# A change to a kernel

A Trainium2 kernel in raw Bass. Each change is traced through the code before it is run; then its result is given, and at the end why.

## The inputs

From the reference program:

~~~python
D_MODEL = 2048
BATCH = 1
SEQ = 256
DEPTH = 2
DEC_BATCH = 8
DEC_SEQ = 16
PAST_LEN = 128
CHUNK = 64
N_EVEN = (DEPTH + 1) // 2
N_ODD = DEPTH // 2
EPS = 1e-6
A_HEADS = 4
A_WIDTH = D_MODEL
A_HEAD_DIM = A_WIDTH // A_HEADS
GMLP_CHUNK = 128
B_HEADS = 8
B_DK = D_MODEL // B_HEADS
B_DV = D_MODEL // B_HEADS
B_WIDTH = B_HEADS * B_DV
ROPE_BASE = 10000.0
C_HEADS = 8
C_DK = D_MODEL // C_HEADS
C_DV = 2 * C_DK
C_WIDTH = C_HEADS * C_DV
GLA_RANK = 16
GLA_GATE_NORM = 16.0
GLA_BLOCK = 16
E_SPLITS = [A_WIDTH, A_WIDTH, A_WIDTH, B_HEADS * B_DK, B_HEADS * B_DK, B_WIDTH, B_WIDTH]
E_IN = sum(E_SPLITS)
E_MIX = A_WIDTH + B_WIDTH
O_SPLITS = [C_HEADS * C_DK, C_HEADS * C_DK, C_WIDTH, C_WIDTH, GLA_RANK]
O_IN = sum(O_SPLITS)
O_MIX = C_WIDTH
kernel_name = 'streaming_gmlp_retnet_gla_adaln'
_drawn_inputs = setup_inputs
def setup_inputs(seed: int = 0) -> dict:
    key = jax.random.key(seed)
    ks = jax.random.split(key, 24)
    f32 = jnp.float32
    nrm = lambda k, shape, s: jax.random.normal(k, shape, f32) * s
    return {
        'x_prompt': nrm(ks[0], (BATCH, SEQ, D_MODEL), 1.0),
        'x_sample': nrm(ks[1], (DEC_BATCH, DEC_SEQ, D_MODEL), 1.0),
        'state_ret': nrm(ks[2], (N_EVEN, DEC_BATCH, B_HEADS, B_DK, B_DV), B_DK ** -0.5),
        'state_gla': nrm(ks[3], (N_ODD, DEC_BATCH, C_HEADS, C_DK, C_DV), C_DK ** -0.5),
        'c_prompt': nrm(ks[4], (BATCH, D_MODEL), 1.0),
        'c_sample': nrm(ks[5], (DEC_BATCH, D_MODEL), 1.0),
        'norm_g': 1.0 + nrm(ks[6], (DEPTH, D_MODEL), 0.02),
        'w_mod': nrm(ks[7], (DEPTH, D_MODEL, 3 * D_MODEL), D_MODEL ** -0.5),
        'b_mod': nrm(ks[8], (DEPTH, 3 * D_MODEL), 0.02),
        'w_in_e': nrm(ks[9], (N_EVEN, D_MODEL, E_IN), D_MODEL ** -0.5),
        'gmlp_ln_g': 1.0 + nrm(ks[10], (N_EVEN, A_WIDTH), 0.02),
        'gmlp_ws': nrm(ks[11], (N_EVEN, A_HEADS, GMLP_CHUNK, GMLP_CHUNK), GMLP_CHUNK ** -0.5),
        'gmlp_bs': 1.0 + nrm(ks[12], (N_EVEN, A_HEADS, GMLP_CHUNK), 0.02),
        'ret_norm_g': 1.0 + nrm(ks[13], (N_EVEN, B_DV), 0.02),
        'w_out_e': nrm(ks[14], (N_EVEN, E_MIX, D_MODEL), E_MIX ** -0.5),
        'w_in_o': nrm(ks[15], (N_ODD, D_MODEL, O_IN), D_MODEL ** -0.5),
        'w_gk2': nrm(ks[16], (N_ODD, GLA_RANK, C_HEADS * C_DK), GLA_RANK ** -0.5),
        'b_gk': nrm(ks[17], (N_ODD, C_HEADS * C_DK), 0.02),
        'gla_norm_g': 1.0 + nrm(ks[18], (N_ODD, C_DV), 0.02),
        'w_out_o': nrm(ks[19], (N_ODD, O_MIX, D_MODEL), O_MIX ** -0.5),
        'final_g': 1.0 + nrm(ks[20], (D_MODEL,), 0.02),
    }
def setup_inputs(seed=0):
    import zlib
    import numpy as np
    out = dict(_drawn_inputs(seed))
    spreads = {}
    factors = {'gmlp_ln_g': 23.303,
     'gmlp_bs': 19.395,
     'ret_norm_g': 27.508,
     'b_gk': 4.852,
     'gla_norm_g': 100.645,
     'final_g': 23.025}
    for name, (base, spread) in spreads.items():
        noise = np.random.default_rng([zlib.crc32(name.encode()), seed]).standard_normal(out[name].shape)
        drawn = base * np.exp(spread * noise) if base else spread * noise
        out[name] = __import__('jax').numpy.asarray(drawn.astype(out[name].dtype))
    for name, factor in factors.items():
        out[name] = (out[name] * factor).astype(out[name].dtype)
    return out
~~~

## The kernel

This version passes the check below. Parts that the changes do not touch are left out, as marked.

~~~python
from contextlib import ExitStack
import numpy as np
import concourse.bass as bass
from concourse import mybir
from concourse.alu_op_type import AluOpType as ALU
F32 = mybir.dt.float32
F32R = mybir.dt.float32r
U8 = mybir.dt.uint8
ACT = mybir.ActivationFunctionType
P = 128
D = 2048
KT = D // P
NB = 8
LS = 16
NT = 3
NTOK = NT * P
SMP = 2 * P
W = 512
PAST = 128
A_HEADS, B_HEADS, C_HEADS = 4, 8, 8
DK = 256
DVB, DVC = 256, 512
# ... lines 23 to 27 left out
CROW = 32
NSLOT = 4
GK = 2
LEAD = 16
# ... lines 32 to 60 left out
Z_RT, Z_GL = NT * A_HEADS, NT * (A_HEADS + B_HEADS)
# ... lines 62 to 65 left out
HC_PW, HC_Q, HC_Q2, HC_K, HC_KE, HC_KO, HC_S = 0, 3, 6, 9, 11, 12, 13
def build(nc, a, consts, outs):
# ... lines 68 to 76 left out
    with ExitStack() as ctx:
        def sb(name, shape, dt=F32):
            return ctx.enter_context(nc.sbuf_tensor(name, shape, dt))
# ... lines 80 to 83 left out
        acc = bank("acc", [P, NT, W])
        T = [bank("turn0", [P, W]), bank("turn1", [P, W])]
        SC = bank("scores", [P, W])
        OB = [bank("mixed0", [P, W]), bank("mixed1", [P, W])]
        raw = [sb(f"raw{j}", [P, GK, W]) for j in range(NSLOT)]
        whi = [sb(f"whi{j}", [P, GK, W], F32R) for j in range(NSLOT)]
        wlo = [sb(f"wlo{j}", [P, GK, W], F32R) for j in range(NSLOT)]
        hT = [sb("hT_hi", [P, KT, NTOK], F32R), sb("hT_lo", [P, KT, NTOK], F32R)]
        yT = [sb("yT_hi", [P, YB, NTOK], F32R), sb("yT_lo", [P, YB, NTOK], F32R)]
        x = sb("x", [P, NT, D])
# ... lines 94 to 100 stand in the diff
        state = [sb(f"state{s}", [P, 1024]) for s in range(NST)]
        qmask = sb("qmask", [P, KH, NB, 32])
        lr3 = sb("lr3", [P, NTOK], F32R)
        with nc.sbuf_tensor("work", [P, 10262], F32) as work:
            pass
        work_r = sb("work_r", [P, 10262], F32R)
# ... lines 107 to 119 left out
        XB = [SC, OB[1]]
        acc2 = [T[1], OB[0], OB[1]]
        PB = [SC, OB[1], T[0], T[1]]
# ... lines 123 to 138 left out
        hc_all, hc = carve(1280, B_HEADS, 16), carve(1408, 16)
        ret_g = carve(1424, DVB)
        qkr = carve(1680, NT, W)
        qkT = carve(3216, 2 * KH, NTOK)
        swp = carve(4752, W)
        sTb = carve(5264, W)
        vb, wb = carve(5776, NT, DVB), carve(6544, NT, DVB)
        onb = carve(7312, NT, DVB)
        kob = carve(8080, DK)
        pst = carve(8336, KH, DVB)
# ... lines 149 to 153 left out
        gk3 = yT[0][:, 4, 0:DK]
        wlr_raw = carve(C0 + 1026, KT, RANK)
        gkw = carve(0, DK)
# ... lines 157 to 162 left out
        pstc = carve(4116, KH, DVC)
        ee = carve(5140, KH, NTOK)
        vc = carve(5908, NT, W)
        wc = [carve(7444, W), carve(7956, W), carve(3348, W)]
        sTc = carve(8468, W)
        def rounded(at, *shape):
# ... lines 169 to 174 stand in the diff
        ko_part = [rounded(C0 + 1026, DK), yT_low(NT * DK, DK)]
        wlr = yT[0][:, :, :].rearrange("p a b -> p (a b)")[:, 0:KT * 3 * RANK].rearrange("p (k c r) -> p k c r", k=KT, c=3)
        lr_low, lr_sum = carve(2560, NTOK)[0:RANK, :], carve(2560 + NTOK, NTOK)[0:RANK, :]
        fin_g = carve(2580, D)
        out_tmp = {"gm": carve(5120, NT, W), "rt": carve(3216, NT, W), "gl": carve(5908, NT, W)}
        out_g = {"gm": carve(6656, 2, W), "rt": carve(5776, 2, W), "last rt": carve(4752, 2, W), "gl": carve(7444, 2, W)}
        edge_g = {"rt": carve(0, 2, W), "gl": carve(276, 2, W)}
        names = """passed hi_ready lo_ready w_used acc_full const_in ws_in bs_in x_in c_in ident_done
            cT_full th_done cT_done zero_done ws_zero ws_masked wsT_full wsT_done
            vrow_in vec_full vec_done gb_in gate_out mod_used modsb_done sel_full sel_done ms_done rstd_done diag_done
            xT_full h_prompt hs_high h_done hT_hi_done hT_done
            ln_in wcur_done va_done va_out mix_full mix_done z_tanh y_done yb_full yb_hi yb_lo g_in x_added
# ... lines 187 to 193 stand in the diff
        acc_out = [sem(f"acc_out{t}") for t in range(NT)]
        main_in = [sem(f"main_in{k}") for k in range(NSLOT)]
        mod_in = [sem(f"mod_in{k}") for k in range(len(MT))]
        st_in = [sem(f"st_in{i}") for i in range(NST)]
        st_out = [sem(f"st_out{i}") for i in range(NST)]
# ... lines 199 to 222 left out
        def up_bank(c, i):
            return (T, OB)[c % 2][i]
        def ret_up_bank(c, i):
            return (T, (OB[0], SC))[c % 2][i]
        def qk_bank(t):
            return (T[0], T[1], SC)[t]
        def turn_tile(t):
            return (T[0], SC, T[0])[t]
        def chunk_bank(c):
            return T[1][:, 0:NTOK] if c == 3 else acc[:, c, 0:NTOK]
        def turn_bank(kind, q, wide):
            if kind == "rt" and not wide:
                return OB[q]
            if kind == "gm":
                return (T[1], SC, OB[0], OB[1])[q] if wide else OB[q % 2]
# ... lines 238 to 304 left out
        def _(sp):
            def load(r, j, src):
# ... lines 307 to 312 left out
                for k in range(GK):
                    dst, part = raw[j][:, k, :], src[:, k]
                    if len(part.shape) == 3:
                        dst = dst.rearrange("p (s n) -> p s n", s=2)
                    sp.dma_start(dst, part).then_inc(raw_in[j], 16)
# ... lines 318 to 409 left out
        def _(pool):
# ... lines 411 to 438 left out
            def low(layer, k):
                pool.wait_ge(s["hT_hi_done"], layer * KT + k + 1)
                pool.tensor_tensor(hT[1][:, k, :], hf[k % 2], hT[0][:, k, :].bitcast(F32),
                                   ALU.subtract).then_inc(s["hT_done"], 1)
# ... lines 443 to 479 left out
            def out(kind, pn, kb, r, ai, yi, oi, edge, before, behind=False):
# ... lines 481 to 487 left out
                if edge:
                    if kind == "gl":
                        pool.wait_ge(s["fg_in"], 16)
                        pool.wait_ge(s["x_stated"], 1)
                        for n, (t, c) in enumerate(((1, 0), (1, 1), (1, 2), (2, 0), (2, 1), (2, 2))):
                            if n == 2:
                                rsqrt(4 + A_HEADS + B_HEADS + C_HEADS, 0, 1)
                            part = x[:, t, W * c:W * c + W]
                            pool.tensor_tensor(part, part, fin_g[:, W * c:W * c + W], ALU.mult).then_inc(s["xg_done"], 1)
# ... lines 497 to 546 left out
            def spread_q(q_samples):
# ... lines 548 to 552 left out
                last.then_inc(s["qm_done"], 1)
# ... lines 554 to 582 left out
            def gate_weights(h):
                pool.dma_start(gkw[0:RANK, :], a["w_gk2"][0, :, bass.ds(h * DK, DK)]).then_inc(s["gkw_in"], 16)
                pool.dma_start(gkw[RANK:RANK + 1, :], a["b_gk"][:, bass.ds(h * DK, DK)]).then_inc(s["gkw_in"], 16)
            def gla(h, r, ai, oi, before, mid, first):
# ... lines 587 to 590 left out
                if first:
                    rsqrt(2 + A_HEADS + B_HEADS, 0, 2)
                    for k in range(4):
                        pool.wait_ge(s["hT_hi_done"], KT + k + 1)
                        pool.wait_ge(s["h_prompt"], KT + k + 1)
                        pool.tensor_tensor(hT[1][:, k, 0:SMP], hp[:, k, :], hT[0][:, k, 0:SMP].bitcast(F32),
                                           ALU.subtract).then_inc(s["hT_done"], 1)
# ... lines 598 to 600 left out
                    pool.tensor_tensor(hT[1][:, 0:4, SMP:NTOK], hs4, hT[0][:, 0:4, SMP:NTOK].bitcast(F32),
                                       ALU.subtract).then_inc(s["hT_done"], 1)
# ... lines 603 to 608 left out
                pool.wait_ge(s["dec_done"], h * 5 + 1)
# ... lines 610 to 619 left out
                for c in range(CH_GL):
# ... lines 621 to 623 left out
                    if c == 3:
                        for cc in range(NST):
                            pool.wait_ge(st_out[cc], h * 32 + 16 * (B_HEADS + 1))
# ... lines 627 to 639 left out
        def _(act):
            def split(r, j):
# ... lines 642 to 644 left out
                act.activation(whi[jj][:, :, :], raw[jj][:, :, :], ACT.Copy).then_inc(s["hi_ready"], 1)
# ... lines 646 to 648 left out
            def split_main(n):
# ... lines 650 to 655 left out
                act.activation(whi[n % NSLOT][:, :, :], main_raw(n), ACT.Copy).then_inc(s["hi_ready"], 1)
            def start():
                act.wait_ge(s["cT_full"], 1)
                act.activation(cth, SC[:, 0:KT * NC9].rearrange("p (k c) -> p k c", k=KT), ACT.Tanh,
                               scale=0.5).then_inc(s["th_done"], 1)
                act.wait_ge(s["vec_full"], 1)
                act.activation(vecT, OB[0][:, 0:P], ACT.Copy).then_inc(s["vec_done"], 1)
            def panel_out(q):
                act.wait_ge(s["mod_used"], NBATCH * q + NBATCH)
                at_least(act, s["sel_full"], q)
                act.activation(modsb, T[0][:, :], ACT.Copy).then_inc(s["modsb_done"], 1)
            def group_out(i):
                act.wait_ge(s["mod_used"], group_end(i))
                act.wait_ge(s["sel_full"], N_FIRST + i - 1)
                act.activation(modsb, T[0][:, :], ACT.Copy).then_inc(s["modsb_done"], 1)
            def prompt(layer, k):
# ... lines 672 to 676 left out
                act.activation(hf[k % 2][:, 0:SMP], x_bank(layer, k)[:, 0:SMP], ACT.Identity,
                               scale=modT[:, KT + k, 0:1], bias=modT[:, k, 0:1]).then_inc(s["h_prompt"], 1)
            def high(layer, k):
                act.wait_ge(s["h_done"], KT + k - 2 if layer else k + 1)
                act.activation(hT[0][:, k, :], hf[k % 2], ACT.Copy).then_inc(s["hT_hi_done"], 1)
            def modulation():
                for m in range(1, 9):
# ... lines 684 to 690 left out
                    if m == 1:
                        for i in range(2):
                            act.wait_ge(s["wsT_full"], i + 1)
                            act.activation(wsT_all[:, :, i, :], OB[i][:, :].rearrange("p (h t) -> p h t", h=A_HEADS),
                                           ACT.Copy).then_inc(s["wsT_done"], 1)
                        split_main(0)
                        split_main(1)
            def turned(before, q0, wide=False):
                kind, h, yi, yb = before
                for q in (q0, q0 + 1):
                    src = turn_bank(kind, q, wide)[:, 0:NTOK].rearrange("p (o n) -> p o n", o=1)
                    act.wait_ge(s["yb_full"], yi + (q + 1))
                    act.activation(yT[0][:, bass.ds(yb + q, 1), :],
                                   src, ACT.Copy, scale=0.5).then_inc(s["yb_hi"], 1)
            def turned_tiles(before):
                kind, h, yi, yb = before
                for t in range(NT):
                    act.wait_ge(s["yb_full"], yi + (t + 1))
                    act.activation(yT[0][:, yb:yb + 4, P * t:P * t + P],
                                   turn_tile(t)[:, :].rearrange("p (q n) -> p q n", q=4),
                                   ACT.Copy, scale=0.5).then_inc(s["yb_hi"], 1)
            def ret_state(before):
                act.wait_ge(s["o_full"], before[1] * 2 + 1)
                act.activation(onb[:, 0:2, :], OB[0][:, :].rearrange("p (t v) -> p t v", t=2), ACT.Copy)\
                   .then_inc(s["rp_done"], 1)
# ... lines 716 to 718 left out
            def gmlp(h, n0, ai, before):
# ... lines 720 to 730 left out
                for p in range(0 if h else 2, 3):
# ... lines 732 to 740 left out
                    else:
                        for t in range(NT):
                            acc_ready(act, t, ai + p, 0, n + 7)
                            act.activation(wz[:, t, :], acc[:, t, :], ACT.Tanh, scale=0.5).then_inc(s["z_tanh"], 1)
# ... lines 745 to 773 left out
            def ret(h, r, ai, oi, before, mid):
# ... lines 775 to 781 left out
                for t in range(NT):
                    acc_ready(act, t, ai, r + 1)
                    act.activation(qkr[:, t, :], acc[:, t, :], ACT.Copy).then_inc(acc_out[t], 1)
# ... lines 785 to 792 left out
                if before:
                    act.wait_ge(s["pst_out"], before[1] * 16 + 16)
                for t in range(NT):
                    act.wait_ge(s["qkT_full"], h * NT + (t + 1))
                    if t == 0:
                        at_least(act, s["x_added"], oi * NT + LEAD)
# ... lines 799 to 812 stand in the diff
                        act.wait_ge(s["gk_full"], h * KH + (kt + 1) + LEAD)
                        act.activation(ee[:, kt, :], OB[kt][:, 0:NTOK], ACT.Abs)
                    act.drain()
                    act.activation(ee, ee, ACT.Exp, scale=-1.0)
                    act.drain()
                    act.activation(ee, ee, ACT.Ln, bias=1.0).then_inc(s["gk_ln"], 1)
# ... lines 819 to 829 left out
                if first:
                    for t in range(NT):
                        acc_ready(act, t, ai, r + 1)
                        act.activation(vc[:, t, :], acc[:, t, :], ACT.Copy).then_inc(acc_out[t], 1)
                    gates()
                else:
                    for c in range(4):
                        acc_ready(act, c, ai, r + 1)
                        ins = act.activation(qkTc[:, c, :], chunk_bank(c), ACT.Copy, scale=(DK ** -0.5, 1.0)[c // 2])
# ... lines 839 to 842 left out
                def factors():
                    act.wait_ge(s["dif_done"], h * 2 + 1)
                    for sign, dst in ((GATE, qd), (-GATE, kd)):
                        act.activation(dst[:, :, 0:SMP], ee[:, :, 0:SMP], ACT.Exp, scale=sign)
                        last = act.activation(dst[:, :, SMP:NTOK], bb[:, :, SMP:NTOK], ACT.Exp, scale=sign)
                    last.then_inc(s["exp_done"], 1)
# ... lines 849 to 853 left out
                    for kt in range(KH):
                        act.activation(ee[:, kt, 0:SMP], bb[:, kt, 0:SMP], ACT.Exp, scale=-GATE, bias=bend[:, kt:kt + 1])
                    act.activation(ee[:, :, SMP:NTOK], ee[:, :, SMP:NTOK], ACT.Exp, scale=-GATE)
                    act.activation(eb, bb[:, :, SMP:NTOK].rearrange("p k (b l) -> p k b l", l=LS)[:, :, :, LS - 1],
                                   ACT.Exp, scale=GATE).then_inc(s["exp_done"], 1)
# ... lines 859 to 879 left out
                act.wait_ge(s["dif_done"], h * 2 + 2)
                level_exp(2)
                split(r + 3, 1)
                act.wait_ge(s["kt_full"], h * 2 + 1)
                act.activation(kt_part[0][:, 0:2, :], T[0][:, :].rearrange("p (t d) -> p t d", t=2), ACT.Copy)\
                   .then_inc(s["kt_done"], 1)
                act.wait_ge(s["kt_full"], h * 2 + 2)
                act.activation(kt_part[0][:, 2, :], T[1][:, 0:DK], ACT.Copy, scale=parity[:, 0:1])
                act.activation(ko_part[0], T[1][:, 0:DK], ACT.Copy, scale=parity[:, 1:2]).then_inc(s["kt_done"], 1)
                split(r + 3, 2)
                act.wait_ge(s["x_added"], oi * NT + LEAD)
                for t in range(NT):
                    acc_ready(act, t, ai + 1, r + 3)
                    act.activation(v_part[0][:, t, :], acc[:, t, :], ACT.Copy).then_inc(s["v_high"], 1)
                    if t == 0:
                        split(r + 3, 3)
                act.wait_ge(s["sT_done"], h + (B_HEADS + 1) + LEAD)
                act.activation(sT_part[0], sTc, ACT.Copy).then_inc(s["sT_high"], 1)
                split(r + 4, 0)
                act.wait_ge(s["o_full"], h * 2 + (2 * B_HEADS + 1))
                for t in range(2):
                    act.activation(onc[:, t, :], OB[t][:, :], ACT.Copy).then_inc(s["op_done"], 1)
                for kt in range(KH):
                    act.wait_ge(s["pst_full"], h * KH + (B_HEADS + kt + 1))
                    act.activation(pstc[:, kt, :], T[kt][:, :], ACT.Copy).then_inc(s["pst_done"], 1)
# ... lines 905 to 907 left out
                for t in range(NT):
# ... lines 909 to 911 left out
                    act.activation(wc[t], acc[:, t, :], ACT.Tanh, scale=0.5).then_inc(s["z_tanh"], 1)
# ... lines 913 to 917 left out
            def first_tiles(r):
                act.wait_ge(s["sel_done"], N_SEL)
                for k in range(4):
                    act.wait_ge(s["xT_full"], KT + k + 1)
                    act.activation(hT[0][:, k, 0:SMP], PB[k][:, 0:SMP], ACT.Identity,
                                   scale=modT[:, KT + k, 0:1], bias=modT[:, k, 0:1]).then_inc(s["hT_hi_done"], 1)
                    act.activation(hp[:, k, :], PB[k][:, 0:SMP], ACT.Identity,
                                   scale=modT[:, KT + k, 0:1], bias=modT[:, k, 0:1]).then_inc(s["h_prompt"], 1)
# ... lines 926 to 938 left out
                act.activation(lr_low, OB[0][2 * RANK:3 * RANK, 0:NTOK], ACT.Copy).then_inc(s["lrT_low"], 1)
# ... lines 940 to 947 left out
            def level_exp(n):
# ... lines 949 to 953 left out
                last.then_inc(s["exp_done"], 1)
            def finish():
                for t in (1, 2):
                    act.wait_ge(s["rstd_done"], 3 + A_HEADS + B_HEADS + C_HEADS + t + 1)
                    act.wait_ge(s["xg_done"], 3 * t)
                    part = x[:, t, 0:D // 2]
                    act.activation(part, part, ACT.Copy, scale=rstd[:, t:t + 1]).then_inc(s["final_low"], 1)
                    act.wait_ge(s["final_low"], t)
                    dst = y_s.rearrange("b l d -> (b l) d") if t == 2 else y_p[0, P * t:P * t + P, :]
                    act.dma_start(dst[:, 0:D // 2], part).then_inc(s["y_out"], 16)
# ... lines 964 to 966 left out
        def _(dve):
            def split(r, j):
                jj, rr = (j + AHEAD) % NSLOT, r + (j + AHEAD) // NSLOT
                dve.wait_ge(s["hi_ready"], 4 * rr + (jj + 1))
                dve.tensor_tensor(wlo[jj][:, :, :], raw[jj][:, :, :], whi[jj][:, :, :].bitcast(F32),
                                  ALU.subtract).then_inc(s["lo_ready"], 1)
# ... lines 973 to 975 left out
            def split_main(n):
                j = n % NSLOT
                dve.wait_ge(s["hi_ready"], n + 1)
                dve.tensor_tensor(wlo[j][:, :, :], main_raw(n), whi[j][:, :, :].bitcast(F32),
                                  ALU.subtract).then_inc(s["lo_ready"], 1)
            def start():
# ... lines 982 to 988 left out
                dve.tensor_scalar(cT[:, :, 0:NC9], cTf, 0.5, None, ALU.mult).then_inc(s["cT_done"], 1)
# ... lines 990 to 1070 left out
            def gates_biased(n):
                dve.wait_ge(s["mod_used"], group_end(G_GATE[n]))
                dve.wait_ge(s["gb_in"], 64 * n + 64)
                dve.tensor_tensor(gb, T[0][:, :], gb, ALU.add).then_inc(s["sel_done"], 1)
# ... lines 1075 to 1094 left out
            def turned(before, q0, wide=False):
                kind, h, yi, yb = before
                for q in (q0, q0 + 1):
                    src = turn_bank(kind, q, wide)[:, 0:NTOK].rearrange("p (o n) -> p o n", o=1)
                    dve.wait_ge(s["yb_hi"], yi + (q + 1))
                    dve.scalar_tensor_tensor(out=yT[1][:, bass.ds(yb + q, 1), :],
                                             in0=src, scalar=0.5,
                                             in1=yT[0][:, bass.ds(yb + q, 1), :].bitcast(F32),
                                             op0=ALU.mult, op1=ALU.subtract).then_inc(s["yb_lo"], 1)
            def turned_tiles(before):
                kind, h, yi, yb = before
                for t in range(NT):
                    dve.wait_ge(s["yb_hi"], yi + (t + 1))
                    hi = yT[0][:, yb:yb + 4, P * t:P * t + P]
                    dve.scalar_tensor_tensor(out=yT[1][:, yb:yb + 4, P * t:P * t + P],
                                             in0=turn_tile(t)[:, :].rearrange("p (q n) -> p q n", q=4), scalar=0.5,
                                             in1=hi.bitcast(F32),
                                             op0=ALU.mult, op1=ALU.subtract).then_inc(s["yb_lo"], 1)
            def silu(z0, th, z, t0=0, t1=NT):
                for t in range(t0, t1):
                    dve.wait_ge(s["z_tanh"], z0 + (t + 1))
                    dve.scalar_tensor_tensor(out=th(t), in0=th(t), scalar=1.0, in1=z(t),
                                             op0=ALU.add, op1=ALU.mult).then_inc(acc_out[t], 1)
# ... lines 1118 to 1180 left out
            def edge_tile(kind, t, ai, oi, r):
                if t == 0:
                    dve.wait_ge(s["edge_in"], 32 if kind == "rt" else 64)
# ... lines 1184 to 1199 left out
            def out(kind, pn, kb, r, ai, yi, oi, edge, before, behind=False):
# ... lines 1201 to 1209 left out
                if edge:
                    stated = stats_before()
                    if kind == "gl":
                        stated.then_inc(s["x_stated"], 1)
                    for t in range(2):
                        edge_tile(kind, t, ai, oi, r)
                        if kind == "gl":
                            tile_norm(t, t + 1, 3 + A_HEADS + B_HEADS + C_HEADS + t + 1)
                            dve.wait_ge(s["fg_in"], 16)
# ... lines 1219 to 1234 left out
                if True:
                    if kind == "rt" and before:
                        ret_norm(before)
                        dve.drain()
                        for t in range(NT):
                            dve.tensor_tensor(onb[:, t, :], onb[:, t, :], wb[:, t, :], ALU.mult).then_inc(s["y_done"], 1)
# ... lines 1241 to 1254 left out
            def ret_update(before, c):
                for i in range(2):
                    dve.wait_ge(s["up_full"], before[1] * (2 * CH_RT) + (2 * c + i + 1))
# ... lines 1258 to 1260 left out
            def ret_norm(before):
                h = before[1]
                dve.wait_ge(s["rp_done"], h + 1)
                dve.wait_ge(s["o_full"], h * 2 + 2)
# ... lines 1265 to 1276 left out
            def ret(h, r, ai, oi, before, mid):
# ... lines 1278 to 1296 left out
                dve.tensor_copy(hc, hc_all[:, bass.ds(h, 1), :].rearrange("p o c -> p (o c)"))
                for t in range(NT):
                    dve.drain()
                    dve.wait_ge(acc_out[t], ai + 1 + LEAD)
                    v = qkr[:, t, :].rearrange("p (q e n) -> p q e n", q=2, e=2)
# ... lines 1302 to 1306 left out
                    v4 = qkr[:, t, :].rearrange("p (q n) -> p q n", q=4)
                    dve.tensor_tensor(v4, v4, cs[:, t:t + 1, :].to_broadcast([P, 4, P]), ALU.mult)
                    dve.drain()
                    o = qkr[:, t, :].rearrange("p (q e n) -> p q e n", q=2, e=2)
                    dve.tensor_tensor(o[:, :, 0, :], o[:, :, 0, :], sv[:, :, 0, :], ALU.subtract)
                    dve.tensor_tensor(o[:, :, 1, :], o[:, :, 1, :], sv[:, :, 1, :], ALU.add).then_inc(s["rot_done"], 1)
                if mid:
                    mid()
                    r, ai = r + 4, ai + 4
                split(r + 2, 0)
                if before and not mid:
                    turned(before, 0)
# ... lines 1319 to 1333 stand in the diff
                    last = dve.scalar_tensor_tensor(out=sTb[:, c0:c1], in0=SC[:, c0:c1],
# ... lines 1335 to 1341 stand in the diff
                last.then_inc(s["ones_done"], 1)
                dve.wait_ge(s["xT_full"], KT + 5)
                v = hs4.rearrange("p k (b l) -> p k b l", b=NB)
                dve.tensor_tensor(v, T[0][:, :].rearrange("p (k b l) -> p k b l", k=4, b=NB), four(KT), ALU.mult)
                dve.drain()
                dve.tensor_tensor(hT[0][:, 0:4, SMP:NTOK].rearrange("p k (b l) -> p k b l", b=NB), v, four(0), ALU.add)\
# ... lines 1348 to 1350 left out
                dve.tensor_tensor(wlr[:, :, 2, :], wlr_raw, wlr[:, :, 0, :].bitcast(F32), ALU.subtract).then_inc(s["lrw_done"], 1)
# ... lines 1352 to 1358 left out
                dve.tensor_tensor(lr_sum, OB[0][0:RANK, 0:NTOK], lr_low, ALU.add).then_inc(s["lrT_sum"], 1)
                split(r + 1, 3)
                dve.wait_ge(s["lrT_hi"], 1)
                dve.tensor_tensor(lr3[32:32 + RANK, :], lr_sum, lr3[0:RANK, :].bitcast(F32),
                                  ALU.subtract).then_inc(s["lrT_done"], 1)
# ... lines 1364 to 1366 left out
            def gate_low(h):
                dve.wait_ge(s["gkw_hi"], h + 1)
                dve.tensor_tensor(gk3[64:64 + RANK + 1, :], gkw[0:RANK + 1, :], gk3[0:RANK + 1, :].bitcast(F32),
                                  ALU.subtract).then_inc(s["gkw_done"], 1)
            def level_diff(n):
# ... lines 1372 to 1374 left out
                for kt in range(KH):
                    last = dve.tensor_tensor(v[:, kt], b[:, kt],
                                             b[:, kt, :, w // 2 - 1:w // 2].to_broadcast([P, SMP // w, w]),
                                             ALU.subtract)
                return last
            def level_mult(n):
# ... lines 1381 to 1388 left out
                last.then_inc(s["dec_done"], 1)
            def gla(h, r, ai, oi, before, mid, first):
# ... lines 1391 to 1399 left out
                for kt in range(KH):
                    dve.scalar_tensor_tensor(out=ee[:, kt, :], in0=OB[kt][:, 0:NTOK], scalar=0.0, in1=ee[:, kt, :],
                                             op0=ALU.min, op1=ALU.subtract).then_inc(s["gk_done"], 1)
# ... lines 1403 to 1419 left out
                last.then_inc(s["dif_done"], 1)
# ... lines 1421 to 1430 left out
                dve.wait_ge(s["exp_done"], h * 5 + 4)
                dve.tensor_tensor(qd, qd, qkTc[:, 0:KH, :], ALU.mult)
                dve.tensor_tensor(kd, kd, qkTc[:, KH:2 * KH, :], ALU.mult).then_inc(s["dec_done"], 1)
                level_mult(0)
                level_mult(1)
                dve.tensor_tensor(ee, ee, qkTc[:, KH:2 * KH, :], ALU.mult).then_inc(s["dec_done"], 1)
# ... lines 1437 to 1439 left out
                dve.wait_ge(s["lev_used"], h + 1)
                level_diff(2).then_inc(s["dif_done"], 1)
                split(r + 3, 0)
                dve.wait_ge(s["exp_done"], h * 5 + 5)
                level_mult(2)
                split(r + 3, 1)
                def scores_masked():
                    dve.wait_ge(s["sc_full"], h + (B_HEADS + 1))
                    apart(dve)
                    dve.copy_predicated(sTc, mask_u, SC[:, :]).then_inc(s["sT_done"], 1)
                def keys_low():
                    dve.wait_ge(s["kt_done"], h * 2 + 2)
# ... lines 1452 to 1456 left out
                    last.then_inc(s["kt_low"], 1)
                def v_low(t):
                    dve.wait_ge(s["v_high"], h * NT + (t + 1))
# ... lines 1460 to 1464 left out
                dve.wait_ge(s["qm_done"], h + (B_HEADS + 1))
# ... lines 1466 to 1471 left out
                dve.wait_ge(s["sT_high"], h + 1)
                dve.tensor_tensor(sT_part[1], sTc, sT_part[0].bitcast(F32), ALU.subtract).then_inc(s["sT_low"], 1)
                split(r + 3, 3)
                ends = isinstance(h, int) and h == C_HEADS - 1
                def sample_norm(between):
                    dve.wait_ge(s["o_full"], h * 2 + (2 * B_HEADS + 2))
# ... lines 1478 to 1483 left out
                def update(c):
                    for i in range(2):
                        b = gla_sample(c, i)
                        dve.wait_ge(s["up_full"], h * (2 * CH_GL) + (2 * N_RT + 2 * c + i + 1))
# ... lines 1488 to 1491 left out
                for g in range(2 * NSLOT - 1):
                    split(r + 4 + g // NSLOT, g % NSLOT)
                    if g == 2:
                        dve.wait_ge(s["op_done"], h * 2 + 2)
# ... lines 1496 to 1516 left out
            def final(t, c):
                part = x[:, t, D // 2 * c:D // 2 * c + D // 2]
# ... lines 1519 to 1521 left out
            def final_high(t):
                dve.wait_ge(s["xg_done"], 3 * t)
                part = x[:, t, 2 * W:3 * W]
                dve.tensor_scalar(part, part, rstd[:, t:t + 1], None, ALU.mult)
                part = x[:, t, 3 * W:4 * W]
# ... lines 1527 to 1534 left out
        def _(pe):
            def mm(out, lhsT, rhs, start=True, stop=True):
                return pe.matmul(out, lhsT, rhs, start=start, stop=stop, skip_group_check=True)
            def mm3(out, a, b, start=True, stop=True):
                mm(out, a[0], b[0], start, False)
                mm(out, a[0], b[1], False, False)
                return mm(out, a[1], b[0], False, stop)
# ... lines 1542 to 1598 left out
            def start():
# ... lines 1600 to 1606 left out
                pe.transpose(OB[0][:, 0:P], vrow, ident[:, :]).then_inc(s["vec_full"], 1)
# ... lines 1608 to 1717 left out
            def gmlp(h, n0, ai, before):
                def mix():
                    pe.wait_ge(s["va_done"], h * NT + NT + LEAD)
                    pe.wait_ge(s["wcur_done"], h + 1)
                    for t in range(NT):
                        mm((OB[0], OB[1], SC)[t][:, :], wsT[:, t // 2, :], va[:, t, :]).then_inc(s["mix_full"], 1)
# ... lines 1724 to 1773 left out
                            turn_out(before, 2, True)
                            pe.wait_ge(s["yb_lo"], before[2] + 2)
                        if g == 2:
                            turned(before)
            def ret_setup():
# ... lines 1779 to 1797 stand in the diff
                for c in range(CH_RT):
                    pe.wait_ge(st_in[c], h * 16 + 16)
                for kt in range(KH):
                    for b in (0, 2, 4, 6, 1, 3, 5, 7):
                        g0, half = 32 * (b // 2), DVB * (b % 4)
                        ins = mm(OB[1][g0:g0 + 32, 0:DVB], qmask[:, kt, b, :],
                                 state[2 * kt + b // 4][:, half:half + DVB], False, kt == KH - 1)
                ins.then_inc(s["o_full"], 1)
            def ret_round(before, c):
                h, kt = before[1], c // 2
                if c:
                    pe.wait_ge(s["up_done"], h * (2 * CH_RT) + 2 * c)
# ... lines 1810 to 1823 stand in the diff
                    ret_read(before)
                    ret_round(before, 0)
                if before:
                    project(r, ai, {0: last_head, 3: lambda: ret_round(before, 2)})
                else:
# ... lines 1829 to 1833 left out
                def turn(t):
                    pe.wait_ge(s["rot_done"], h * NT + (t + 1))
                    for q in range(4):
                        ins = pe.transpose(qk_bank(t)[:, P * q:P * q + P], qkr[:, t, P * q:P * q + P], ident[:, :])
# ... lines 1838 to 1845 left out
                def scores():
# ... lines 1847 to 1849 left out
                    at_least(pe, s["sT_done"], h + LEAD)
                    for k0, q0, n, c0 in ((0, 0, 256, 0), (128, 128, 128, 256), (256, 256, 128, 384)):
                        for kt in range(KH):
                            ins = mm(SC[:, c0:c0 + n], qkT[:, KH + kt, k0:k0 + P], qkT[:, kt, q0:q0 + n],
# ... lines 1854 to 1912 left out
            def gla(h, r, ai, oi, before, mid, first):
# ... lines 1914 to 1944 left out
                def diagonal():
                    pe.wait_ge(s["dec_done"], h * 5 + 1)
# ... lines 1947 to 1951 left out
                def level(n):
                    w = 64 << n
                    v = lev[n % 2]
                    pe.wait_ge(s["dec_done"], h * 5 + (2, 3, 5)[n])
# ... lines 1956 to 1961 left out
                def key_tails():
                    pe.wait_ge(s["dec_done"], h * 5 + 4)
                    pe.wait_ge(s["qkT_done"], h * NT + (B_HEADS + 1) * NT)
                    for t in range(NT):
# ... lines 1966 to 1968 left out
                        if t:
                            ins.then_inc(s["kt_full"], 1)
                def lower_blocks():
                    diagonal()
                    level(0).then_inc(s["lev_used"], 1)
# ... lines 1974 to 1982 left out
                def prompt():
                    for t in range(NT):
                        pe.wait_ge(acc_out[t], ai + 2 + LEAD)
                    pe.wait_ge(s["sT_low"], h + 1)
                    pe.wait_ge(s["gk_done"], h * KH + KH)
                    v = [[part[:, t, :] for part in v_part] for t in range(NT)]
                    sT = [[part[:, P * i:P * i + P] for part in sT_part] for i in range(4)]
                    mm3(OB[0][:, :], sT[0], v[0])
                    mm3(OB[1][:, :], sT[1], v[0], True, False)
                    mm3(OB[1][:, :], sT[2], v[1], False, True).then_inc(s["o_full"], 1)
                    pe.wait_ge(s["kt_low"], h + 1)
# ... lines 1994 to 1998 left out
                    pe.wait_ge(s["qm_done"], h + (B_HEADS + 1))
                def from_states(c):
                    kt = c // 4
                    for cc in (c, c + 1):
                        pe.wait_ge(st_in[cc % NST], h * 32 + 16 * (B_HEADS + cc // NST + 1))
                    for cc in (c, c + 1):
                        for i in range(2):
                            b = gla_sample(cc, i)
                            g0 = 32 * (b // 2)
                            ins = mm(SC[g0:g0 + 32, :], qmask[:, kt, b, :], state[cc % NST][:, W * i:W * i + W],
                                     False, c >= 4)
                    if c == CH_GL - 2:
                        ins.then_inc(s["o_full"], 1)
                def to_states(c):
# ... lines 2013 to 2015 left out
                    else:
                        pe.wait_ge(s["op_done"], h * 2 + 2)
                        pe.wait_ge(s["pst_done"], h * KH + (B_HEADS + 2))
                    for kp, vp in ((0, 0), (0, 1), (1, 0)):
                        for cc in (c, c + 1):
                            for i in range(2):
                                b = gla_sample(cc, i)
                                g0, k_tok = 32 * (b // 2), (kt_part[kp][:, 2, :], ko_part[kp])[b % 2]
                                ins = mm(up_bank(cc, i)[:, :], k_tok[g0:g0 + 32, P * kt:P * kt + P],
                                         v_part[vp][g0:g0 + 32, 2, :], kp + vp == 0, kp == 1)
                                if kp:
                                    ins.then_inc(s["up_full"], 1)
# ... lines 2028 to 2037 left out
def shape_constants():
# ... lines 2039 to 2049 left out
    hc = np.zeros((P, B_HEADS, 16), np.float64)
# ... lines 2051 to 2094 left out
~~~

## The check

Each version is built for the chip and then run in the instruction-level simulator with its race detector on. The run must end, and the outputs must be finite and agree with the reference within bounds. A version can fail by a data race, a semaphore race, a deadlock, NaN or inf, wrong values, a read of memory that it has not written, or a refusal by the build. The simulator fills memory that was never written with NaN and refuses most reads of bytes that still belong to an earlier tile.

## Change 1, to the kernel above

~~~diff
--- before.py
+++ after.py
@@ -94,7 +94,9 @@
         ident = sb("ident", [P, P])
         sel = sb("sel", [P, NC9])
         modT = sb("modT", [P, 2 * KT, NC9])
-        cT = sb("cT", [P, KT, CROW])
+        with nc.sbuf_tensor("cT", [P, KT, CROW], F32) as cT:
+            pass
+        cT_r = sb("cT_r", [P, KT * CROW], F32R)
         small = sb("small", [P, 32])
         stats = sb("stats", [P, NT, 4, 6])
         cst = sb("cst", [P, 4])
@@ -169,6 +171,12 @@
             return carve(at, *shape, of=work_r)
         def yT_low(at, n):
             return yT[1][:, 4:8, :].rearrange("p a b -> p (a b)")[:, at:at + n]
+        rv_high = rounded(5776, NT, DVB)
+        rv_low = [rounded(4496, DVB), rounded(3216, DVB), lr3[:, 0:DVB]]
+        rs_part = [rounded(3984, W), rounded(5264, W)]
+        rk_high = [rounded(4752, 2, DK)[:, t, :] for t in range(2)] + [cT_r[:, DK * e:DK * e + DK] for e in range(2)]
+        rk_low = [rounded(1680, NT, W)[:, t, DK:2 * DK] for t in range(NT)] + [rounded(8080, DK)]
+        rk_scale = (HC_K, HC_K + 1, HC_KE, HC_KO)
         v_part = [rounded(5908, NT, W), rounded(2580, NT, W)]
         sT_part = [rounded(5140, W), yT_low(1024, W)]
         kt_part = [rounded(1812, NT, DK), yT_low(0, NT * DK).rearrange("p (t d) -> p t d", t=NT)]
@@ -187,7 +195,7 @@
             rt_const rot_done qkT_full qkT_done sc_full sT_done kd_done qm_done v_done o_full o_done
             pst_full pst_done pst_out up_full up_done
             gl_const lrw_in lrw_hi lrw_done lrT_low lrT_sum lrT_full ones_done lrT_hi lrT_done gkw_in gkw_hi gkw_done gk_full gk_ln
-            gk_done rp_done op_done dif_done exp_done dec_done lev_used kt_full kt_done kt_low sT_high sT_low v_high edge_in fg_in x_stated xg_done
+            gk_done rp_done op_done dif_done exp_done dec_done lev_used kt_full kt_done kt_low sT_high sT_low v_high rk_highs rs_highs rs_lows rv_lows edge_in fg_in x_stated xg_done
             final_low final_done y_out""".split()
         s = {n: sem(n) for n in names}
         raw_in = [sem(f"raw_in{j}") for j in range(NSLOT)]
@@ -799,14 +807,20 @@
                     act.activation(qkT[:, :, P * t:P * t + P], qk_bank(t)[:, :].rearrange("p (q n) -> p q n", q=4),
                                    ACT.Copy).then_inc(s["qkT_done"], 1)
                 split(r + 2, 2)
+                for i in range(4):
+                    last = act.activation(rk_high[i], qkr[:, min(i, 2), DK:2 * DK], ACT.Copy,
+                                          scale=hc[:, rk_scale[i]:rk_scale[i] + 1])
+                last.then_inc(s["rk_highs"], 1)
                 split(r + 2, 3)
                 splits(r + 3)
                 for t in range(NT):
                     acc_ready(act, t, ai + 1, r + 3)
                     if t == 0:
                         act.wait_ge(s["y_done"], h * NT + Z_RT + LEAD)
-                    act.activation(vb[:, t, :], acc[:, t, 0:DVB], ACT.Copy).then_inc(s["v_done"], 1)
+                    act.activation(rv_high[:, t, :], acc[:, t, 0:DVB], ACT.Copy).then_inc(s["v_done"], 1)
                     act.activation(wb[:, t, :], acc[:, t, DVB:W], ACT.Tanh, scale=0.5).then_inc(s["z_tanh"], 1)
+                act.wait_ge(s["sT_done"], h + 1 + LEAD)
+                act.activation(rs_part[0], sTb, ACT.Copy).then_inc(s["rs_highs"], 1)
             def gla(h, r, ai, oi, before, mid, first):
                 def gates():
                     for kt in range(KH):
@@ -1319,15 +1333,18 @@
                 for j in range(1, NSLOT):
                     split(r + 2, j)
                 dve.wait_ge(s["qkT_full"], h * NT + NT)
-                k2 = qkr[:, 2, DK:2 * DK]
                 if isinstance(h, int) and h == 0:
                     dve.wait_ge(s["gate_out"], 64 * len(G_GATE))
-                dve.tensor_scalar(kob, k2, hc[:, HC_KO:HC_KO + 1], None, ALU.mult)
-                for t in range(2):
-                    kt_ = qkr[:, t, DK:2 * DK]
-                    dve.tensor_scalar(kt_, kt_, hc[:, HC_K + t:HC_K + t + 1], None, ALU.mult)
+                def key_low(i):
+                    return dve.scalar_tensor_tensor(out=rk_low[i], in0=qkr[:, min(i, 2), DK:2 * DK],
+                                                    scalar=hc[:, rk_scale[i]:rk_scale[i] + 1],
+                                                    in1=rk_high[i].bitcast(F32), op0=ALU.mult, op1=ALU.subtract)
+                dve.wait_ge(s["rk_highs"], h + 1)
+                key_low(3)
+                key_low(0)
+                key_low(1)
                 dve.drain()
-                dve.tensor_scalar(k2, k2, hc[:, HC_KE:HC_KE + 1], None, ALU.mult).then_inc(s["kd_done"], 1)
+                key_low(2).then_inc(s["kd_done"], 1)
                 splits(r + 3)
                 dve.wait_ge(s["sc_full"], h + 1)
                 for n, (c0, c1) in enumerate(((0, 256), (256, 384), (384, 512))):
@@ -1335,7 +1352,14 @@
                                                     scalar=hc[:, HC_PW + n:HC_PW + n + 1], in1=mask01[:, c0:c1],
                                                     op0=ALU.mult, op1=ALU.mult)
                 last.then_inc(s["sT_done"], 1)
-                silu(h * NT + Z_RT, lambda t: wb[:, t, :], lambda t: acc[:, t, DVB:W])
+                dve.wait_ge(s["qm_done"], h + 1)
+                for t in range(NT):
+                    dve.wait_ge(s["z_tanh"], h * NT + (Z_RT + t + 1))
+                    dve.tensor_tensor(rv_low[t], acc[:, t, 0:DVB], rv_high[:, t, :].bitcast(F32), ALU.subtract)\
+                       .then_inc(s["rv_lows"], 1)
+                    silu(h * NT + Z_RT, lambda t: wb[:, t, :], lambda t: acc[:, t, DVB:W], t, t + 1)
+                dve.wait_ge(s["rs_highs"], h + 1)
+                dve.tensor_tensor(rs_part[1], sTb, rs_part[0].bitcast(F32), ALU.subtract).then_inc(s["rs_lows"], 1)
             def first_tiles(r):
                 for p in (0, 32, 64):
                     last = dve.tensor_copy(lr3[p:p + 32, :], ident[p:p + 32, (RANK, 0, 64 + RANK)[p // 32]:(RANK, 0, 64 + RANK)[p // 32] + 1].to_broadcast([32, NTOK]))
@@ -1779,19 +1803,21 @@
                 pass
             def ret_prompt(before):
                 h = before[1]
-                pe.wait_ge(s["sT_done"], h + 1 + LEAD)
-                pe.wait_ge(s["v_done"], h * NT + NT)
+                pe.wait_ge(s["rs_lows"], h + 1)
+                pe.wait_ge(s["rv_lows"], h * NT + NT)
                 pe.wait_ge(s["o_done"], h * NT + LEAD)
-                mm(OB[0][:, 0:DVB], sTb[:, 0:P], vb[:, 0, :])
-                mm(OB[0][:, DVB:W], sTb[:, P:2 * P], vb[:, 0, :], True, False)
-                mm(OB[0][:, DVB:W], sTb[:, 2 * P:3 * P], vb[:, 1, :], False, True).then_inc(s["o_full"], 1)
+                v = [(rv_high[:, t, :], rv_low[t]) for t in range(NT)]
+                sT = [[part[:, P * i:P * i + P] for part in rs_part] for i in range(4)]
+                mm3(OB[0][:, 0:DVB], sT[0], v[0])
+                mm3(OB[0][:, DVB:W], sT[1], v[0], True, False)
+                mm3(OB[0][:, DVB:W], sT[2], v[1], False, True).then_inc(s["o_full"], 1)
                 pe.wait_ge(s["kd_done"], h + 1)
                 for kt in range(KH):
                     for t in range(2):
-                        ins = mm(T[1][:, DVB * kt:DVB * kt + DVB], qkr[:, t, DK + P * kt:DK + P * kt + P],
-                                 vb[:, t, :], t == 0, t == 1)
+                        k_tok = [part[t][:, P * kt:P * kt + P] for part in (rk_high, rk_low)]
+                        ins = mm3(T[1][:, DVB * kt:DVB * kt + DVB], k_tok, v[t], t == 0, t == 1)
                 ins.then_inc(s["pst_full"], 1)
-                mm(OB[1][:, 0:DVB], sTb[:, 3 * P:4 * P], vb[:, 2, :], True, False)
+                mm3(OB[1][:, 0:DVB], sT[3], v[2], True, False)
                 pe.wait_ge(s["qm_done"], h + 1)
             def ret_read(before):
                 h = before[1]
@@ -1810,14 +1836,16 @@
                 else:
                     pe.wait_ge(s["rp_done"], h + 1)
                     pe.wait_ge(s["pst_done"], h + 1)
-                for e, k_tok in enumerate((qkr[:, 2, DK:2 * DK], kob)):
-                    for cc in (c, c + 1):
-                        for i in range(2):
-                            g0 = 32 * (2 * (cc % 2) + i)
-                            ins = mm(ret_up_bank(cc, i)[:, DVB * e:DVB * e + DVB],
-                                     k_tok[g0:g0 + 32, P * kt:P * kt + P], vb[g0:g0 + 32, 2, :])
-                            if e:
-                                ins.then_inc(s["up_full"], 1)
+                for e in range(2):
+                    for kp, vp in ((rk_high, rv_high[:, 2, :]), (rk_high, rv_low[2]), (rk_low, rv_high[:, 2, :])):
+                        for cc in (c, c + 1):
+                            for i in range(2):
+                                g0 = 32 * (2 * (cc % 2) + i)
+                                ins = mm(ret_up_bank(cc, i)[:, DVB * e:DVB * e + DVB],
+                                         kp[2 + e][g0:g0 + 32, P * kt:P * kt + P], vp[g0:g0 + 32, :],
+                                         kp is rk_high and vp is not rv_low[2], kp is rk_low)
+                                if e and kp is rk_low:
+                                    ins.then_inc(s["up_full"], 1)
             def ret(h, r, ai, oi, before, mid):
                 def last_head():
                     ret_prompt(before)
~~~

### Trace

1. The diff, hunk by hunk.
 - `cT` is released, then `cT_r` [P, 512] F32R is allocated.
 - New F32R views are made: `rv_high`, `rv_low`, `rs_part`, `rk_high`, `rk_low`, plus the tuple `rk_scale`.
 - Four semaphores are added: `rk_highs`, `rs_highs`, `rs_lows`, `rv_lows`.
 - ACT gains four key copies, writes v to `rv_high`, and copies `sTb` to `rs_part[0]`.
 - DVE replaces key scaling by `key_low`, and adds low parts of v and of the scores.
 - PE `ret_prompt` uses `mm3` on OB[0], T[1] and OB[1].
 - PE `ret_round` makes three products per half of an update bank.

2. Addresses in words of `work`. `qkr` is 1680..3216, `qkT` 3216..4752, `swp` 4752..5264, `sTb` 5264..5776, `vb` 5776..6544, `wb` 6544..7312, `kob` 8080..8336. In `qkT`, queries are blocks 0 and 1 (3216..3984), keys 2 and 3 (3984..4752). `rv_high` sits on `vb`. `rv_low[1]` is 3216..3472 in the queries. `rs_part[0]` is 3984..4496 and `rv_low[0]` is 4496..4752, both in the keys, touching without overlap. `rs_part[1]` is `sTb` in place. `rk_high[0:2]` is `swp`, and `rk_low` is the key halves of `qkr` plus `kob`. `cT_r` holds 16*32 = 512 words, exactly two slices of 256, the same bytes as `cT`. SBUF does not grow.

3. Can ACT write `rk_high[0]` while DVE still uses `swp`? ACT has passed `qkT_full` for t = 2. PE reaches that only after `rot_done` h*3+3, raised by the last DVE add that reads `sv`. The same chain orders `qkr` and the `hc` copy before ACT. The suspicion closes at that wait.

4. Does DVE later change `hc` under ACT's scale read? DVE waits `rk_highs` h+1 in this head, and `hc` is rewritten only in the next one. ACT copies i = 0..3 with columns 9, 10, 11, 12; `last` carries the increment, and ScalarE is a strict FIFO.

5. `key_low` order: 3 reads `qkr[:,2]` into `kob`; 0 and 1 work in place on tiles 0 and 1; after `dve.drain()`, 2 overwrites tile 2. The reader of tile 2 is finished by then. `kd_done` on the last one covers all four. For h = 0 the `gate_out` wait still precedes the write to `kob`.

6. Does the write to `cT_r` hit modulation reads of `cT`? ACT is behind `qkT_full` of head 0, so PE matmuls issued earlier have completed (the Trainium skill's tensor engine page: matmuls complete in program order). DVE waits for all gate output in head 0, so gate panels precede this head's tail. The modulation's own lines are left out, but no printed line uses `cT` later. For later heads, the PE reads of `rk_high[2]` and `[3]` are in `ret_round(before, 0)` and `(before, 2)`, inside the q/k projection, ahead of the new transposes.

7. Scores. DVE writes `sTb` after `sc_full`, increments `sT_done`; ACT waits h+1+LEAD, then writes 3984..4496. The PE reads of keys are over at `sc_full`. The printed constant LEAD matches the former PE wait. DVE waits `rs_highs` h+1 before subtracting in place, so ACT's read of `sTb` is done; PE waits `rs_lows` h+1. First head 1, middle head 4 gives 5, last gives 8, one increment each.

8. v low. Could `rv_low[1]` cover queries still being spread? DVE first waits `qm_done` h+1, the same count PE used. For t = 0, `z_tanh` is waited before the read of acc; the tanh follows the `rv_high` copy on ACT, so both ACT reads of that bank are over and no bank conflict arises. `acc_out[t]` rises at the silu after the subtract, DVE being FIFO. `rv_lows` gains 3 per head: 3, then 15 for h = 4, then 24 for h = 7, against h*3+3.

9. A cycle? ACT's v loop does not need DVE's new waits on `qm_done`, `z_tanh` and `rs_highs`, only splits that DVE issues before them; `rk_highs`, which DVE awaits ahead of `splits(r + 3)`, is raised by ACT before that loop. DVE waits `sc_full`, raises `sT_done`, then needs `z_tanh` from ACT; ACT asks for `sT_done` only after all tanh. Pool's `spread_q` needs `qkT`, which is early in ACT; its remaining waits are left out. No loop appears in the printed lines.

10. `lr3` as `rv_low[2]`: its last reads are in `ret_round`, before the `up_full` increment that ends the bank. `first_tiles` writes `lr3` without a wait of its own, but DVE's `ret_update` has waited for `up_full` of those banks in its earlier program. The call list is left out; the printed `ret_update` is what releases these updates. Rows 96 to 127 are not refilled by `first_tiles`, and its fills and the gate factors use rows below 96.

11. The layer output after the last head. `out_tmp["rt"]` is 3216..4752, now holding `rs_part[0]` and two `rv_low` parts. It receives results from acc, and that acc needs the last head's y, hence the completed prompt products. `out_g["last rt"]` is 4752..5776, now over `rk_high[0:2]` and `rs_part[1]`. Its load wait is left out. However, the old code had to protect `sTb` there until the `sT[3]` product, and that product follows the `pst` products that read `rk_high[0:2]` on PE. A wait protecting the 5264 half also protects the 4752 half if both halves share it; the second half of that statement is not printed.

12. PSUM flags. OB[0] columns 0:256 complete, then columns 256:512 start once, with `sT[2]` continuing by False. T[1] per kt: t = 0 starts, t = 1 continues and stops; the kt = 1 start clears bits of a finished group. OB[1] starts with `sT[3]`, then queries accumulate. In `ret_round` e is outermost, and c = 0 gives T[0], T[1], OB[0], SC, four banks. The start test is true only for (high, high): `rv_low[2]` is a stored object, so its `is` test works. The last pair starts nothing and stops. `up_full` rises four times per call, on e = 1 and the low keys, as before. The e = 1 start clears bits only after e = 0 is final.

13. Operands. Every matmul operand is F32R on both sides; the engines write them as F32R, and 32-row slices start at 0, 32, 64, 96. DVE's SBUF inputs all start in partition 0. ScalarE may take a [128,1] scale pointer.

14. Reuse by the next head: `qkr`, `swp`, `qkT` and `rv_high` are rewritten only after acc of the next projection is full, and `ret_prompt` and both `ret_round` calls are issued inside that projection. Numerically, high plus low parts replace full-precision operands, omitting only low times low.

15. Weighing: no printed line leaves a fault. The riskiest new accesses are `rk_high[0:2]` beside the last gate load, with its wait left out, and `rv_low[1]` over the queries, closed by `dve.wait_ge(s["sc_full"], h + 1)`. The forecast is a pass.

Verdict before the run: it passes the check (chance of passing: 80 in 100).

### Result

The version passed the check. It also gave the right result on a Trainium2 chip.

## Why change 1 passed

A near version failed with a data race:

~~~text
PsumBankConflict: PSUM bank conflict (core 0): DVE READ(acc) and the earlier Activation READ(acc) both use PSUM bank 0, partitions 0-31, and nothing orders them: the earlier instruction is Activation instruction #257 and engine DVE is only synchronized with Activation instructions through #256.
Prior Instruction I-4381 : ACT Activation out=[dt.float32@work_set+6544:[[10262, 128], [1, 256]]] in=[dt.float32@acc_set+256:[[1536, 128], [1, 256]], 0, 0.5, 0] func=ActivationFunctionType.Tanh  update:S[z_tanh]++1
[cut]
~~~

From that version to this one:

~~~diff
--- before.py
+++ after.py
@@ -1355,5 +1355,5 @@
                 dve.wait_ge(s["qm_done"], h + 1)
                 for t in range(NT):
-                    dve.wait_ge(s["v_done"], h * NT + (t + 1))
+                    dve.wait_ge(s["z_tanh"], h * NT + (Z_RT + t + 1))
                     dve.tensor_tensor(rv_low[t], acc[:, t, 0:DVB], rv_high[:, t, :].bitcast(F32), ALU.subtract)\
                        .then_inc(s["rv_lows"], 1)
~~~

The easiest place to break is the new DVE read of `acc[:, t, 0:DVB]` for `rv_low[t]`. ACT reads the same PSUM bank twice: the copy into `rv_high[:, t, :]` increments `v_done`, then the Tanh of `acc[:, t, DVB:W]` increments `z_tanh`. The columns differ, but one t is one 512-word bank.

The near version waited only for `v_done`. DVE could then read the bank while the Tanh read it. The message names this pair: instruction #257 is the Tanh with input at `acc_set+256` and output at `work_set+6544`, which is `wb[:, 0, :]`. DVE was synchronized only through #256, which by the printed order is likely the v copy.

This version waits for `z_tanh` at `h * NT + (Z_RT + t + 1)`, raised by the Tanh itself, so both ACT reads are finished. The following `silu` waits for the same value and then increments `acc_out[t]`, so PE cannot refill the bank before DVE has read it.

The deciding rule is in the message and in the Trainium skill's PSUM page: two engines on one bank and quadrant must be ordered, reads against reads included. That page also reports an error and mostly wrong data on the chip for such reads; the near version on a chip is not run. Before the change, DVE's only printed read of this bank in this tail was inside `silu`, behind `z_tanh`.

The trace in hindsight. The forecast was right. Step 8 decided it: `z_tanh` is waited before the bank is read, and it names the bank conflict. Its counts hold: 3, 15 and 24 `rv_lows` for heads 0, 4 and 7. 

Step 6 leans partly on DVE's `gate_out` wait, which does not order ACT's copies into `cT_r`; what remains is PE's program order before `qkT_full`, with the modulation's lines left out. Steps 9, 10 and 11 also rest on left-out lines: Pool's waits, the call order around `lr3`, and the load into `out_g["last rt"]`. The pass settles these doubts for the checker. Step 15 ranks the `z_tanh` read below two others, though the near version shows it was the tight one.

To carry over. When a change adds a second engine's read of a PSUM tile, check that its wait follows the other engine's last access to that whole bank and quadrant, not only the instruction that produced the operand or read the same columns.
